# A change to a kernel

A Trainium2 kernel in raw Bass. Each change is traced through the code before it is run; then its result is given, and at the end why.

## The inputs

From the reference program:

~~~python
D_MODEL = 1024
BATCH = 1
SEQ = 1024
DEPTH = 2
CTX_LEN = 256
GRID_W = 64
Q_BLOCK = 128
ROPE_BASE = 10000.0
EPS = 1e-6
GQA_HEADS = 8
GQA_KV_HEADS = 2
GQA_HEAD_DIM = 64
MLA_HEADS = 8
MLA_Q_RANK = 256
MLA_KV_RANK = 128
MLA_NOPE_DIM = 64
MLA_ROPE_DIM = 32
MLA_V_DIM = 64
ATTN_WIDTH = GQA_HEADS * GQA_HEAD_DIM + MLA_HEADS * MLA_V_DIM
ATTN_SPLITS = (GQA_HEADS * GQA_HEAD_DIM, GQA_KV_HEADS * GQA_HEAD_DIM, GQA_KV_HEADS * GQA_HEAD_DIM,
               MLA_Q_RANK, MLA_KV_RANK, MLA_ROPE_DIM, ATTN_WIDTH)
ATTN_IN = (GQA_HEADS + 2 * GQA_KV_HEADS) * GQA_HEAD_DIM + MLA_Q_RANK + MLA_KV_RANK + MLA_ROPE_DIM + ATTN_WIDTH
HY_WIDTH = D_MODEL
HY_ORDER = 2
HY_SHORT = 3
HY_BANDS = 16
HY_EMB = 1 + 2 * HY_BANDS
HY_FFN = 64
HY_FAST_DECAY = 0.3
HY_SLOW_DECAY = 1.5
HY_DECAY_TARGET = 1e-2
CONV_CH = D_MODEL // 2
CONV_WIDTH = 31
SB_HEADS = 8
SB_HEAD_DIM = 64
SB_WIDTH = SB_HEADS * SB_HEAD_DIM
EV_IN = 2 * CONV_CH + 3 * SB_WIDTH
EV_OUT_IN = CONV_CH + SB_WIDTH
def setup_inputs(seed=0):
    out = dict(first_inputs(seed))
    for name, value in second_inputs(seed + 1).items():
        if name != "x":
            out[name + "_2"] = value
    return out
def setup_inputs(seed=0):
    import zlib
    import numpy as np
    out = dict(_drawn_inputs(seed))
    spreads = {}
    factors = {'attn_q_norm': 5.718,
     'attn_k_norm': 7.489,
     'mla_q_norm': 6.615,
     'hy_conv_b': 17.534,
     'hy_freq': 4.135,
     'ev_dw_b_2': 3.386,
     'ev_ln_b_2': 4.556,
     'ev_q_g_2': 3.668,
     'ev_k_g_2': 5.114,
     'od_rg_b_2': 25.375,
     'od_ig_b_2': 8.0,
     'hy_ffn_b2': 3.209}
    for name, (base, spread) in spreads.items():
        noise = np.random.default_rng([zlib.crc32(name.encode()), seed]).standard_normal(out[name].shape)
        drawn = base * np.exp(spread * noise) if base else spread * noise
        out[name] = __import__('jax').numpy.asarray(drawn.astype(out[name].dtype))
    for name, factor in factors.items():
        out[name] = (out[name] * factor).astype(out[name].dtype)
    return out
~~~

## The kernel

This version passes the check below. Parts that the changes do not touch are left out, as marked.

~~~python
from contextlib import ExitStack
import math
import numpy as np
import concourse.bass as bass
from concourse import mybir
F32 = mybir.dt.float32
I32 = mybir.dt.int32
ALU = mybir.AluOpType
ACT = mybir.ActivationFunctionType
AX = mybir.AxisListType
P = 128
D = 1024
KT = D // P
L = 1024
# ... lines 15 to 35 left out
def signals(n):
    return n + START
def tools(nc, ctx, tag):
    used, fresh = [], []
    def sb(name, shape, dt=F32):
        return ctx.enter_context(nc.sbuf_tensor(f"{tag}_{name}", shape, dt))
    def pb(name, shape, dt=F32):
        return ctx.enter_context(nc.psum_tensor(f"{tag}_{name}", shape, dt))
    def sem(name, software=False):
        if software:
            fresh.append(nc.alloc_semaphore(f"{tag}_{name}"))
            return fresh[-1]
        used.append(ctx.enter_context(nc.semaphore(f"{tag}_{name}")))
        return used[-1]
# ... lines 50 to 73 left out
class Chain:
    def __init__(self, eng, sem, start=0):
        self.eng, self.sem, self.start, self.n = eng, sem, start, 0
    def link(self, ins):
        self.n += 1
        ins.then_inc(self.sem, 1)
        self.eng.wait_ge(self.sem, signals(self.start + self.n))
def stage_constants(nc, d, ident):
    with ExitStack() as ctx:
        sb, pb, sem, begin = tools(nc, ctx, "const")
# ... lines 84 to 91 left out
EXPERTS = GROUPS * PER_GROUP
# ... lines 93 to 104 left out
        sb, pb, sem, begin = tools(nc, ctx, "mod")
# ... lines 106 to 214 left out
def attention_project(nc, tag, d, ident, src, n_tiles, key0, vec, with_queries):
# ... lines 216 to 232 left out
    with ExitStack() as ctx:
        sb, pb, sem, begin = tools(nc, ctx, tag)
# ... lines 235 to 255 left out
        turn = pb("turn", [P, 2, 4, P])
# ... lines 257 to 638 left out
def stage_attention(nc, d, ident, ahead):
# ... lines 640 to 648 left out
    with ExitStack() as ctx:
        sb, pb, sem, begin = tools(nc, ctx, "att")
# ... lines 651 to 653 left out
        nmax, total, inv = sb("nmax", [P, 2]), sb("total", [P, 2]), sb("inv", [P, 4])
# ... lines 655 to 657 left out
        turn = pb("turn", [P, 2, 4, P])
# ... lines 659 to 682 left out
        with nc.Block() as block:
# ... lines 684 to 753 left out
            def _(dve):
# ... lines 755 to 758 left out
                def body(n, more):
# ... lines 760 to 766 left out
                    def invert(j):
                        dve.wait_ge(expd, signals(n * PAIR + (j + 1)))
                        dve.wait_ge(o_done, signals(n * PAIR + max(j - 3, 0)))
                        nc.vector.reciprocal(inv[:, j % 4:j % 4 + 1], total[:, j % 2:j % 2 + 1]).then_inc(inverted, 1)
# ... lines 771 to 774 left out
                    def normalise(c):
# ... lines 776 to 780 left out
                        for u in range(2):
                            j = 2 * c + u
                            nc.vector.tensor_scalar(o[:, s, j % TT, :], turn[:, bank("back", c), 0, u * HD:(u + 1) * HD],
                                                    inv[:, j % 4:j % 4 + 1], None, ALU.mult).then_inc(o_done, 1)
# ... lines 785 to 800 left out
            def _(pe):
# ... lines 802 to 817 left out
                def body(n, shared, following):
# ... lines 819 to 828 left out
                    def turn_probs(j, g):
                        emptied("probs", j, g)
                        k, m = KGROUPS[g]
                        for a in range(m):
                            last = nc.tensor.transpose(turn[:, bank("probs", j, g), a, :], probs[:, j % 2, (k + a) * P:(k + a + 1) * P],
# ... lines 834 to 844 left out
                    def back(c):
                        pe.wait_ge(oT_out, signals(n * COUPLES + (c + 1)))
                        emptied("back", c)
                        for u in range(2):
                            mm = nc.tensor.matmul(turn[:, bank("back", c), 0, u * HD:(u + 1) * HD], oT[:, c % 2, u * P:(u + 1) * P],
# ... lines 850 to 881 left out
def rows_of(n, s, slots=2):
    return bass.ds(n * (slots * P) + s * P, P)
# ... lines 884 to 893 left out
def three_parts(eng, n_tiles, front, ahead, middle, back, after, prepare=None):
    pairs = n_tiles // 2
    def pair(n, more):
        front(n + 1, 0)
        ahead(n + 1, 1)
# ... lines 899 to 902 left out
        if more:
            ahead(n + 2, 0)
# ... lines 905 to 909 left out
    ahead(1, 0)
# ... lines 911 to 942 left out
    sb, _, sem, _ = tools(nc, ctx, f"{tag}_early")
# ... lines 944 to 948 left out
def project_out(nc, tag, ident, src, gate, w, gain, resid, dst, final_w=None, norm=None, route=None, early=None, ahead=None):
    S = 2
    planes = len(src.shape) == 3
    with ExitStack() as ctx:
        sb, pb, sem, begin = tools(nc, ctx, tag)
# ... lines 954 to 979 left out
        turn = pb("turn", [P, 2, 4, P])
        acc = pb("acc", [P, 2, NC])
        logits = turn[:, 0, 0, :].rearrange("p (t e) -> p t e", e=EXPERTS)
# ... lines 983 to 989 left out
        begin(ahead[1] if ahead is not None else ())
        with nc.Block() as block:
            @block.sync
            def _(sp):
# ... lines 994 to 1027 left out
                if ahead is not None:
                    ahead[0](sp)
# ... lines 1030 to 1067 left out
            def _(act):
                def front(n, s):
# ... lines 1070 to 1072 left out
                    nc.scalar.activation(aT[:, s, 0:4, :], turn[:, 0, :, :], ACT.Copy).then_inc(aT_act, 1)
# ... lines 1074 to 1104 left out
            def _(dve):
# ... lines 1106 to 1111 left out
                def front(n, s):
# ... lines 1113 to 1115 left out
                    nc.vector.tensor_copy(aT[:, s, 4:KT, :], turn[:, 1, :, :]).then_inc(aT_dve, 1)
# ... lines 1117 to 1173 left out
            def _(pe):
                pe.sem_inc(product, 2 * S)
                pe.sem_inc(turned, 2 * S)
                def front(n, s):
# ... lines 1178 to 1183 left out
                    for half, emptied in enumerate((aT_act, aT_dve)):
                        pe.wait_ge(emptied, signals(t))
                        for j in range(4):
                            kt = half * 4 + j
                            last = nc.tensor.transpose(turn[:, half, j, :], tile[:, kt * P:(kt + 1) * P], ident[:, :])
# ... lines 1189 to 1200 left out
                def turn_normed(n, s):
                    t = n * S + s
                    pe.wait_ge(normed, signals(t + 1))
                    if route is not None and isinstance(n, int) and (n, s) == (TT // S - 1, S - 1):
# ... lines 1205 to 1229 left out
PH = 4
CCH = 256
PASSES = 2 * D // CCH
MT = L // PH // P
TILES = PH * MT
QP = D // CCH
TAPS = 3
def stage_hyena_project(nc, d, ident, hT, svec, early, conv):
    CH_TILES = D // P
    with ExitStack() as ctx:
        sb, pb, sem, begin = tools(nc, ctx, "hyp")
# ... lines 1241 to 1249 left out
        turn = pb("turn", [P, 2, 4, P])
# ... lines 1251 to 1262 left out
        with nc.Block() as block:
            @block.sync
            def _(sp):
                def load(i, s):
                    sp.wait_ge(product, signals(i * CH_TILES + (s + 1) * HALF_TILES))
                    sp.dma_start(weights[:, s, :, :], wv[:, :, bass.ds(i * D + s * NC, NC)]).then_inc(w_in[s], 16)
                def store(i, m):
# ... lines 1270 to 1272 left out
                    quarter, c = m * P // CCH, m * P % CCH
                    dst = d["parts"][bass.ds(i * QP + quarter, 1), :, c:c + P].rearrange("a (t p) c -> p (a t) c", p=P)
# ... lines 1275 to 1315 left out
            def _(act):
                def centre(i, m):
# ... lines 1318 to 1321 left out
                    nc.scalar.activation(u[:, s, :], acc[:, s, :], ACT.Identity, bias=taps[:, TAPS, bass.ds(q, 1)],
                                         scale=taps[:, 1, bass.ds(q, 1)]).then_inc(centred, 1)
                def empty(i, m):
# ... lines 1325 to 1328 left out
                    nc.scalar.activation(uT[:, s, 0:4, :], turn[:, 0, :, :], ACT.Copy).then_inc(uT_act, 1)
# ... lines 1330 to 1340 left out
            def _(dve):
                def sides_of(i, m):
# ... lines 1343 to 1345 left out
                    nc.vector.scalar_tensor_tensor(u[:, s, 1:L], acc[:, s, 0:L - 1], taps[:, 0, bass.ds(q, 1)], u[:, s, 1:L],
                                                   ALU.mult, ALU.add).then_inc(sides, 1)
                    dve.wait_ge(sides, signals(q + 1))
                    nc.vector.scalar_tensor_tensor(u[:, s, 0:L - 1], acc[:, s, 1:L], taps[:, 2, bass.ds(q, 1)], u[:, s, 0:L - 1],
                                                   ALU.mult, ALU.add).then_inc(conved, 1)
                def empty(i, m):
# ... lines 1352 to 1355 left out
                    nc.vector.tensor_copy(uT[:, s, 4:TT, :], turn[:, 1, :, :]).then_inc(uT_dve, 1)
# ... lines 1357 to 1364 left out
                nc.vector.tensor_copy(taps[:, :, :].rearrange("p j q -> p (j q)"), turn[:, 0, 0, 0:(TAPS + 1) * COLS])\
# ... lines 1366 to 1381 left out
            def _(pe):
# ... lines 1383 to 1392 left out
                def turning(i, m):
                    q = i * CH_TILES + m
                    pe.wait_ge(conved, signals(q + 3))
                    for half, emptied in enumerate((uT_act, uT_dve)):
                        pe.wait_ge(emptied, signals(q))
                        for j in range(4):
                            t = half * 4 + j
                            last = nc.tensor.transpose(turn[:, half, j, :], u[:, m % 2, t * P:(t + 1) * P], ident[:, :])
# ... lines 1401 to 1407 left out
                nc.tensor.transpose(turn[:, 0, 0, 0:rows], tap_rows[:, :], ident[0:rows, 0:rows]).then_inc(taps_turned, 1)
# ... lines 1409 to 1435 left out
    sb, _, sem, _ = tools(nc, ctx, "hyp_early")
# ... lines 1437 to 1446 left out
class Filter:
    def __init__(self, nc, ctx):
        sb, _, sem, _ = tools(nc, ctx, "lc_early")
        self.fwd = sb("fwd", [P, MT, PH + 1, 2, MT * P])
        self.hid = sb("hid", [HY_FFN + 1, TILES, P])
        self.w3 = sb("w3", [HY_FFN + 1, PASSES, 2, CCH])
        self.negt, self.deltas, self.ones = sb("negt", [P, TILES]), sb("deltas", [P, CCH]), sb("ones", [P, P])
# ... lines 1454 to 1456 left out
def load_filter(sp, d, conv):
    w3v = d["hy_ffn_w3"][0].rearrange("k (o v q c) -> o v k q c", o=2, v=2, c=CCH)
    b3v = d["hy_ffn_b3"].rearrange("a (o v q c) -> o v a q c", o=2, v=2, c=CCH)
# ... lines 1460 to 1465 left out
    sp.dma_start(conv.deltas[:, :], row(d["k_deltas"][0:CCH], P)).then_inc(conv.deltas_in, 16)
    sp.dma_start(conv.fwd[:, :, :, :, :], d["k_fwd"]).then_inc(conv.mats_in, 16)
def stage_long_conv(nc, d, conv):
    with ExitStack() as ctx:
        sb, pb, sem, begin = tools(nc, ctx, "lc")
# ... lines 1471 to 1484 stand in the diff
        x_bank = [pb(f"x_bank{b}", [P, 2, CCH]) for b in range(PH)]
        y_bank = [pb(f"y_bank{b}", [P, MT, CCH]) for b in range(2)]
        n_bank = pb("n_bank", [P, NC])
        u_in, part_in, z_out, f_made, u_made, k_made = (
            sem(n) for n in ("u_in", "part_in", "z_out", "f_made", "u_made", "k_made"))
        x_copied = [sem(f"x_copied{b}") for b in range(PH)]
# ... lines 1491 to 1497 stand in the diff
        conv_done = sem("conv_done")
# ... lines 1499 to 1507 stand in the diff
            return buf[:, :, :].rearrange("p (t r) c -> p t r c", r=PH)
        def passes(eng, prologue, body):
            prologue()
            with eng.Fori(0, PASSES - 2) as i:
                body(i, True, True)
            body(PASSES - 2, True, False)
            body(PASSES - 1, False, False)
        def u_copied(i, ft):
            return i * COPIES + (MT + ft + 1)
        def k_copied(j, ft):
            return j * COPIES + (ft + 1)
        def turn(engine, even_sum, odd_sum, even_diff, odd_diff, out, way):
            tt = engine.tensor_tensor
            tt(out[:, 0, :, :], even_sum, odd_sum, ALU.add)
            tt(out[:, 2, :, :], even_sum, odd_sum, ALU.subtract)
            for k, re, im in ((way, ALU.subtract, ALU.add), (4 - way, ALU.add, ALU.subtract)):
                tt(out[:, k, 0, :], even_diff[:, 0, :], odd_diff[:, 1, :], re)
                last = tt(out[:, k, 1, :], even_diff[:, 1, :], odd_diff[:, 0, :], im)
            return last
        begin()
        with nc.Block() as block:
            @block.sync
            def _(sp):
# ... lines 1531 to 1543 stand in the diff
                    if more:
                        sp.dma_start(tiled(part), tokens(i + (QP + 1))).then_inc(part_in, 16)
                passes(sp, lambda: None, body)
            @block.tensor
            def _(pe):
# ... lines 1549 to 1558 stand in the diff
                                         start=True, stop=True).then_inc(f_made, 1)
                def gather(out, terms):
                    for n, (m, x) in enumerate(terms):
                        mm = nc.tensor.matmul(out, m, x, start=(n == 0), stop=(n == len(terms) - 1))
                    return mm
                def transform(parts, copied, done):
                    for ft in range(MT):
                        f = slice(ft * P, (ft + 1) * P)
                        for b in range(PH):
                            pe.wait_ge(x_copied[b], signals(copied(ft)))
                            for cs in range(2):
                                last = gather(x_bank[b][:, cs, :], [
                                    (fwd[:, t, m, mcs, f], x(t)) for m, mcs, x in parts(b, cs) for t in range(MT)])
                            last.then_inc(done, 1)
                def u_parts(r, cs):
                    return [(r, cs, lambda t: u[:, t * PH + r, :])]
                def k_parts(b, cs):
                    def at(r, v):
                        return lambda t: filt[:, t * PH + r, v, :]
                    if b in (0, 2):
                        return [(b, cs, at(b, cs))]
                    if b == 1:
                        return [(1, cs, at(1, cs)), (3, cs, at(3, cs))]
                    return [(1, cs, at(1, 1 - cs)), (PH, cs, at(3, 1 - cs))]
# ... lines 1583 to 1588 stand in the diff
                    gather(n_bank[:, 0:CCH], [(ones[:, :], total[:, t, :]) for t in range(NF)]).then_inc(normed, 1)
                def prologue():
                    pe.wait_ge(w3_sums, signals(3))
                    pe.wait_ge(ones_ready, signals(2))
                    filters(0, range(NF))
# ... lines 1594 to 1620 stand in the diff
            @block.scalar
            def _(act):
                def load_deltas(j):
                    act.dma_start(deltas[:, :], row(d["k_deltas"][bass.ds(j * CCH, CCH)], P)).then_inc(deltas_in, 16)
                def decays(j):
                    act.wait_ge(deltas_in, signals(j * 16 + 16))
                    act.wait_ge(filt_ready, signals(j * NF))
                    for t in range(NF):
                        nc.scalar.activation(decay[:, t, :], deltas[:, :], ACT.Exp, scale=negt[:, t:t + 1]).then_inc(decayed, 1)
                def sizes(j):
                    for n in range(SUMS):
                        act.wait_ge(filt_ready, signals(j * NF + (2 * n + 2)))
                        act.wait_ge(totalled, signals(j * SUMS + max(n - 1, 0)))
# ... lines 1634 to 1639 stand in the diff
                def k_copies(j):
                    act.wait_ge(vk_ready, signals(j * MT))
                    copies(j, k_made, xk)
                def prologue():
                    act.wait_ge(w3_in, signals(16 * 10))
                    decays(0)
                    sizes(0)
# ... lines 1647 to 1662 stand in the diff
                passes(act, prologue, body)
            @block.vector
            def _(dve):
                tt = nc.vector.tensor_tensor
                def filters(j, tiles):
                    dve.wait_ge(k_made, signals(j * NX))
                    dve.wait_ge(totalled, signals(j * SUMS))
                    for t in tiles:
                        dve.wait_ge(f_made, signals(j * NF + (t + 1)))
                        dve.wait_ge(decayed, signals(j * NF + (t + 1)))
                        made = tt(filt[:, t, :, :], x_bank[t % PH][:, :, :],
                                  decay[:, t, :].unsqueeze(1).to_broadcast([P, 2, CCH]), ALU.mult)
                        if t == 0:
                            made.then_inc(first_sum, 1)
                            dve.wait_ge(first_sum, signals(j * FIX + 1))
                            tt(first[:, :], filt[0:1, 0, 0, :], filt[0:1, 0, 1, :], ALU.add).then_inc(first_sum, 1)
                            dve.wait_ge(first_sum, signals(j * FIX + 2))
                            for v in range(2):
                                made = nc.vector.tensor_scalar(filt[0:1, 0, v, :], first[:, :], 0.5, None, ALU.mult)
                        made.then_inc(filt_ready, 1)
                def totals(j, part):
                    dve.wait_ge(normed, signals(j))
                    for n in part:
                        dve.wait_ge(sized, signals(j * SUMS + (n + 1)))
                        tt(total[:, 2 * n:2 * n + 2, :], mag[:, n % 2, :, 0, :], mag[:, n % 2, :, 1, :],
                           ALU.max).then_inc(totalled, 1)
# ... lines 1689 to 1696 stand in the diff
                def inverse_size(j):
                    dve.wait_ge(size_kept, signals(j + 1))
                    for b in range(2):
                        dve.wait_ge(y_scaled[b], signals(j * (PH // 2)))
                    nc.vector.reciprocal(rnorm[:, :], size[:, :]).then_inc(rn_made, 1)
                def keep_size(j):
                    dve.wait_ge(rn_made, signals(j))
                    nc.vector.tensor_copy(size[:, :], n_bank[:, 0:CCH]).then_inc(size_kept, 1)
# ... lines 1705 to 1711 stand in the diff
                    dve.wait_ge(k_steps, signals(j * MT + (ft + 1)))
                    turn(nc.vector, ktmp[:, 0, :, :], x[:, 1, :, :], ktmp[:, 1, :, :], x[:, 3, :, :],
                         vk[:, ft, :, :, :], 1).then_inc(vk_ready, 1)
                def prologue():
                    filters(0, range(NF))
                    totals(0, range(SUMS))
                    tap(0)
                    keep_size(0)
                    for ft in range(MT):
                        k_butterfly(0, ft)
                    filters(1, range(NF))
                    totals(1, range(SUMS))
# ... lines 1724 to 1763 stand in the diff
                        keep_size(i + 2)
                passes(dve, prologue, body)
            @block.gpsimd
            def _(pool):
                tt = nc.gpsimd.tensor_tensor
                def body(i, more, ahead):
# ... lines 1770 to 1780 left out
def stage_even_project(nc, d, ident, hT, early):
# ... lines 1782 to 1784 left out
    with ExitStack() as ctx:
        sb, pb, sem, begin = tools(nc, ctx, "evp")
# ... lines 1787 to 1800 left out
        turn = acc[:, 4:6, :].rearrange("p b (c n) -> p b c n", n=P)
# ... lines 1802 to 1806 left out
        gate_made, value_made, sigmoid, gated, tapped = (
            sem(n) for n in ("gate_made", "value_made", "sigmoid", "gated", "tapped"))
# ... lines 1809 to 1818 left out
        with nc.Block() as block:
# ... lines 1820 to 1848 left out
            def _(pe):
# ... lines 1850 to 1859 left out
                for ct in range(CT):
                    last = nc.tensor.transpose(turn[:, 0, ct, 0:CONV_W], tap_rows[:, ct * P:(ct + 1) * P],
                                               ident[0:CONV_W, 0:CONV_W])
                last.then_inc(tap_turned, 1)
                for ct in range(CT):
                    for slot, bank, made, used in ((1, 0, gate_made, sigmoid), (0, 2, value_made, gated)):
                        pe.wait_ge(w_in[slot], signals(16))
                        pe.wait_ge(used, signals(ct))
                        channels(bank, slot, ct).then_inc(made, 1)
# ... lines 1869 to 1887 left out
                for t in range(TT):
# ... lines 1889 to 1894 left out
                    if t == 0:
                        pe.wait_ge(tapped, signals(CT * CONV_W))
                    if t >= 2:
                        pe.wait_ge(ln_read, signals(t - 1))
                    for ct in range(CT):
                        last = nc.tensor.transpose(turn[:, t % 2, ct, :], conv[:, ct, t * P:(t + 1) * P], ident[:, :])
# ... lines 1901 to 1954 left out
            def _(dve):
                def gate(ct):
                    dve.wait_ge(value_made, signals(ct + 1))
                    dve.wait_ge(sigmoid, signals(ct + 1))
                    if ct >= 2:
                        dve.wait_ge(tapped, signals((ct - 1) * CONV_W))
# ... lines 1961 to 1963 left out
                def convolve(ct, a, b):
                    for j in range(a, b):
# ... lines 1966 to 1972 left out
                        ins.then_inc(tapped, 1)
                        dve.wait_ge(tapped, signals(ct * CONV_W + j + 1))
# ... lines 1975 to 1982 left out
                nc.vector.tensor_copy(taps[:, :, :], turn[:, 0, :, 0:CONV_W]).then_inc(taps_ready, 1)
# ... lines 1984 to 2000 left out
                for t in range(TT):
                    s = t % 2
                    link = Chain(dve, ln_steps, t * LN_STEPS).link
                    dve.wait_ge(ln_turned, signals(t + 1))
                    x = turn[:, s, :, :].rearrange("p c n -> p (c n)")
# ... lines 2006 to 2010 left out
                    nc.vector.tensor_scalar(ln[:, s, :], x, mv[:, s, 0:1], rstd[:, s, :], ALU.subtract, ALU.mult)\
# ... lines 2012 to 2016 left out
    sb, _, sem, _ = tools(nc, ctx, "evp_early")
# ... lines 2018 to 2026 left out
def stage_stick_breaking(nc, d, ident, ahead):
    STEPS = PAIRS * TT
    with ExitStack() as ctx:
        sb, pb, sem, begin = tools(nc, ctx, "sba")
# ... lines 2031 to 2036 left out
        after, barred = sb("after", [P, P]), sb("barred", [P, P])
        oT, o = sb("oT", [P, 2, P]), sb("o", [P, 2, TT, P])
        scores = pb("scores", [P, 2, L])
        turn = pb("turn", [P, 2, 4, P])
# ... lines 2041 to 2053 left out
        begin(ahead[1])
        with nc.Block() as block:
            @block.sync
            def _(sp):
# ... lines 2058 to 2067 left out
                ahead[0](sp)
# ... lines 2069 to 2081 left out
            def _(act):
# ... lines 2083 to 2089 left out
                def empty(u):
                    if u >= 2:
                        act.wait_ge(weighted, signals(u - 1))
                    for a, (h, k, m) in enumerate(groups(u)):
                        at = turns_before(u) + a
                        act.wait_ge(turned, signals(at + 1))
                        nc.scalar.activation(weightT[:, u % 2, h, k:k + m, :], turn[:, at % 2, 0:m, :], ACT.Copy).then_inc(emptied, 1)
# ... lines 2097 to 2144 left out
            def _(pe):
# ... lines 2146 to 2161 left out
                def turn_weights(u):
                    pe.wait_ge(weighed, signals(u + 1))
                    for i, (h, k, m) in enumerate(groups(u)):
# ... lines 2165 to 2167 left out
                        for a in range(m):
                            c = L - keys(u) + (k + a) * P
                            last = nc.tensor.transpose(turn[:, at % 2, a, :], weight[:, u % 2, h, c:c + P], ident[:, :])
# ... lines 2171 to 2205 left out
def stage_recurrence(nc, d, ident, hT, gain, resid, dst, norm, route):
# ... lines 2207 to 2209 left out
    with ExitStack() as ctx:
        sb, pb, sem, begin = tools(nc, ctx, "lru")
# ... lines 2212 to 2222 left out
        px, py, pr, pi = (pb(n, [P, 2, NC]) for n in ("px", "py", "pr", "pi"))
# ... lines 2224 to 2226 left out
        x_made, y_made, centred, conv_steps, conved, gelued, gates_made = (
            sem(n) for n in ("x_made", "y_made", "centred", "conv_steps", "conved", "gelued", "gates_made"))
# ... lines 2229 to 2268 left out
        with nc.Block() as block:
            @block.sync
            def _(sp):
                def load(i, m):
                    at = i * (SL * P) + m * P
                    for v, base in enumerate((D, 0)):
                        sp.dma_start(weights[:, m, v, :, :], wv[:, :, bass.ds(at + base, P)]).then_inc(w_in[m], 16)
                    for v, w in enumerate(("od_rg_w_2", "od_ig_w_2")):
                        sp.dma_start(gate_w[:, m, v, :], d[w][0, bass.ds(i * SL + m, 1), :, :].rearrange("a k j -> k (a j)"))\
# ... lines 2278 to 2330 left out
            def _(pe):
# ... lines 2332 to 2337 left out
                def front(i, m):
# ... lines 2339 to 2343 left out
                    multiply(py, m, 1).then_inc(y_made, 1)
# ... lines 2345 to 2400 left out
            def _(act):
# ... lines 2402 to 2405 left out
                def front(i, m):
                    q = i * SL + m
                    act.wait_ge(x_made, signals(q + 1))
                    if not (isinstance(i, int) and q < 2):
                        act.wait_ge(gates_made, signals(q - 1))
                        act.wait_ge(driven, signals(q - 1))
                    nc.scalar.activation(xc[:, m % 2, :], flat(px), ACT.Identity, bias=cols[:, 0, bass.ds(q, 1)],
                                         scale=taps[:, LRU_W - 1, bass.ds(q, 1)]).then_inc(centred, 1)
                    act.wait_ge(y_made, signals(q + 1))
# ... lines 2415 to 2563 left out
MAX_PER = L // MB
PARTS = 3
def moe_route(nc, d, tag, ident, scores_in, dest, gate, tokens, owners, changes, room, load_first, outer):
    with ExitStack() as ctx:
        sb, pb, sem, begin = tools(nc, ctx, tag)
# ... lines 2569 to 2583 left out
        more = sb("more", [P, EXPERTS, MAX_PER])
# ... lines 2585 to 2717 left out
def moe_blocks(nc, d, tag, ident, layer, tokens, vecs, owners, changes, w1, w3, w2, w_in, resid, resid_rows, resid_in):
    S = 2
    with ExitStack() as ctx:
        sb, pb, sem, begin = tools(nc, ctx, tag)
# ... lines 2722 to 2729 left out
        turn = pb("turn", [P, 2, 4, P])
# ... lines 2731 to 2739 left out
        y_made, y_act, y_dve = sem("y_made"), sem("y_act"), sem("y_dve")
# ... lines 2741 to 2754 left out
        with nc.Block() as block:
            @block.sync
            def _(sp):
# ... lines 2758 to 2764 left out
                def up_weights(t, experts):
                    for m, made in enumerate((h1_made, h3_made)):
                        sp.wait_ge(made, signals(t))
                        refill(m, experts)
                def down_weights(t, experts):
                    sp.wait_ge(y_made, signals(t))
# ... lines 2771 to 2801 left out
            def _(dve):
                def column(n, s):
                    dve.wait_ge(x_in[s], n * 16)
                    nc.vector.tensor_copy(token[:, s:s + 1], tokens[:, bass.ds(n * S + s, 1)]).then_inc(token_ready, 1)
# ... lines 2806 to 2820 left out
                def turn_hidden(n, s):
                    b = n * S + s
                    dve.wait_ge(hid_turned, signals(b + 1))
                    dve.wait_ge(y_made, signals(b))
                    nc.vector.tensor_copy(hidT[:, :, :], hturn[:, :, :]).then_inc(hidT_ready, 1)
                def result(n, s):
                    dve.wait_ge(y_made, signals(n * S + (s + 1)))
# ... lines 2828 to 2849 left out
            def _(act):
# ... lines 2851 to 2864 left out
                def result(n, s):
                    b = n * S + s
                    act.wait_ge(y_made, signals(b + 1))
# ... lines 2868 to 2886 left out
            def _(pe):
# ... lines 2888 to 2896 left out
                def up(n, s, m):
                    b = n * S + s
                    w, out, made, used = ((w1, h1, h1_made, silued), (w3, h3, h3_made, gated))[m]
# ... lines 2900 to 2908 left out
                    mm.then_inc(made, 1)
# ... lines 2910 to 2916 left out
                def down(n, s):
# ... lines 2918 to 2927 left out
                    mm.then_inc(y_made, 1)
# ... lines 2929 to 2943 left out
def load_part(sp, d, layer, dst, m, one, new=None):
# ... lines 2945 to 2947 left out
def moe_combine(nc, d, tag, ident, y, x, x_in, dst, gain, dest, gate, norm=None):
    S = 4
    with ExitStack() as ctx:
        sb, pb, sem, begin = tools(nc, ctx, tag)
# ... lines 2952 to 2973 left out
        with nc.Block() as block:
# ... lines 2975 to 2986 left out
            def _(pool):
                def gather(t):
# ... lines 2989 to 2991 left out
                    for a in range(TOP):
                        pool.indirect_dma_start(y[:, s, a, :], None, d["y_rows"],
                                                bass.IndirectOffsetOnAxis(ap=dest[:, a, t:t + 1], axis=0)).then_inc(y_in[s], 16)
# ... lines 2995 to 3110 left out
        sb, _, sem, _ = tools(nc, ctx, f"moe{layer}")
# ... lines 3112 to 3148 left out
def constants():
# ... lines 3150 to 3159 left out
    inv = waves.reshape(MT * P, PH, 2, MT, P).transpose(4, 3, 1, 2, 0) / L
# ... lines 3161 to 3179 left out
def program(nc, d):
# ... lines 3181 to 3186 left out
    with ExitStack() as ctx:
# ... lines 3188 to 3192 left out
        with ExitStack() as outer:
            conv = Filter(nc, outer)
            with nc.sbuf_tensor("hy_hT", [P, KT, L], F32) as hT, ExitStack() as inner:
                hyp_early, hyp_ahead = hyena_weights(nc, d, inner)
                with ExitStack() as inmost:
                    early, ahead = weights_ahead(nc, inmost, "ao", d["attn_w_out"][0])
# ... lines 3199 to 3203 left out
        with nc.sbuf_tensor("ev_hT", [P, KT, L], F32) as hT, ExitStack() as inner:
# ... lines 3205 to 3210 left out
        with nc.sbuf_tensor("od_hT", [P, KT, L], F32) as hT:
            with ExitStack() as inner:
                early, ahead = weights_ahead(nc, inner, "eo", d["ev_out_w_2"][0])
# ... lines 3214 to 3231 left out
~~~

## The check

Each version is built for the chip and then run in the instruction-level simulator with its race detector on. The run must end, and the outputs must be finite and agree with the reference within bounds. A version can fail by a data race, a semaphore race, a deadlock, NaN or inf, wrong values, a read of memory that it has not written, or a refusal by the build. The simulator fills memory that was never written with NaN and refuses most reads of bytes that still belong to an earlier tile.

## Change 1, to the kernel above

~~~diff
--- before.py
+++ after.py
@@ -1471,14 +1471,15 @@
         fwd, hid, w3, negt, deltas, ones = conv.fwd, conv.hid, conv.w3, conv.negt, conv.deltas, conv.ones
         mats_in, deltas_in, w3_in, w3_sums, ones_ready = conv.mats_in, conv.deltas_in, conv.w3_in, conv.w3_sums, conv.ones_ready
         inv = sb("inv", [P, MT, PH, 2, MT * P])
-        skip, skip_in = sb("skip", [1, PASSES * CCH]), sem("skip_in")
+        skip = sb("skip", [1, CCH])
         decay, mag = sb("decay", [P, TILES, CCH]), sb("mag", [P, 2, 2, 2, CCH])
         filt = sb("filt", [P, TILES, 2, CCH])
         first, extra = sb("first", [1, CCH]), sb("extra", [1, CCH])
         total, size, rnorm = sb("total", [P, TILES, CCH]), sb("size", [P, CCH]), sb("rnorm", [P, CCH])
         u, part = sb("u", [P, TILES, CCH]), sb("part", [P, TILES, CCH])
         xu, xk = sb("xu", [P, MT, PH, 2, CCH]), sb("xk", [P, MT, PH, 2, CCH])
-        tmp, ktmp = sb("tmp", [P, PH, 2, CCH]), sb("ktmp", [P, 2, 2, CCH])
+        tmp, work = sb("tmp", [P, PH, 2, CCH]), sb("work", [P, PH, 2, CCH])
+        ktmp = tmp[:, 0:2, :, :]
         vk = sb("vk", [P, MT, PH, 2, CCH])
         z = sb("z", [P, MT, PH, 2, CCH])
         y = sb("y", [P, 2, MT, CCH])
@@ -1491,7 +1492,7 @@
         decayed, filt_ready, first_sum, totalled, normed, rn_made, size_kept, extra_made, tapped = (
             sem(n) for n in ("decayed", "filt_ready", "first_sum", "totalled", "normed", "rn_made", "size_kept",
                              "extra_made", "tapped"))
-        sized = sem("sized")
+        sized, skip_in, xu_read = sem("sized"), sem("skip_in"), sem("xu_read")
         u_steps, k_steps, vk_ready, z_made, y_made = (
             sem(n) for n in ("u_steps", "k_steps", "vk_ready", "z_made", "y_made"))
         y_scaled = [sem(f"y_scaled{b}") for b in range(2)]
@@ -1499,9 +1500,12 @@
         NF, NX = TILES, MT * PH
         SUMS = NF // 2
         COPIES = 2 * MT
-        U_STEPS = 7
+        U_STEPS = 6
         FIX = 2
         skips = d["hy_skip"].rearrange("a o c -> a (o c)")
+        z_last = filt[:, :, :, :].rearrange("p (m r) v c -> p m r v c", r=PH)
+        def product_of(i):
+            return z_last if isinstance(i, int) and i == PASSES - 1 else z
         def tokens(plane):
             return d["parts"][bass.ds(plane, 1), :, :].rearrange("a (t p r) c -> p (a t) r c", p=P, r=PH)
         def tiled(buf):
@@ -1531,13 +1535,19 @@
                 def load_u(i):
                     sp.wait_ge(u_made, signals(i * NX))
                     sp.dma_start(tiled(u), tokens(i)).then_inc(u_in, 16)
-                sp.dma_start(skip[:, :], skips).then_inc(skip_in, 16)
+                def load_skip(j):
+                    sp.wait_ge(tapped, signals(j))
+                    sp.dma_start(skip[:, :], skips[:, bass.ds(j * CCH, CCH)]).then_inc(skip_in, 16)
+                load_skip(0)
                 load_u(0)
                 sp.dma_start(tiled(part), tokens(QP)).then_inc(part_in, 16)
                 sp.dma_start(inv[:, :, :, :, :], d["k_inv"]).then_inc(mats_in, 16)
+                load_skip(1)
                 def body(i, more, ahead):
                     if more:
                         load_u(i + 1)
+                    if ahead:
+                        load_skip(i + 2)
                     sp.wait_ge(conv_done, signals(i * PH + PH))
                     sp.dma_start(tokens(i + QP), tiled(part)).then_inc(z_out, 16)
                     sp.wait_ge(z_out, signals(i * 16 + 16))
@@ -1549,10 +1559,9 @@
                 def filters(j, tiles):
                     for t in tiles:
                         b = t % PH
-                        if t < PH:
-                            if not isinstance(j, int) or j:
-                                pe.wait_ge(x_copied[b], signals(j * COPIES - MT))
-                        else:
+                        if not isinstance(j, int) or j:
+                            pe.wait_ge(x_copied[b], signals(j * COPIES - (MT if t < PH else 0)))
+                        if t >= PH:
                             pe.wait_ge(filt_ready, signals(j * NF + (t - PH + 1)))
                         nc.tensor.matmul(x_bank[b][:, :, :].rearrange("p v c -> p (v c)"), hid[:, t, :],
                                          w3[:, bass.ds(j, 1), :, :].rearrange("k a v c -> k (a v c)"),
@@ -1583,6 +1592,12 @@
                 def k_transform(j):
                     pe.wait_ge(tapped, signals(j + 1))
                     transform(k_parts, lambda ft: k_copied(j, ft) - 1, k_made)
+                def u_transform(j):
+                    pe.wait_ge(u_in, signals(j * 16 + 16))
+                    transform(u_parts, lambda ft: u_copied(j, ft) - 1, u_made)
+                def tiles_gone(j):
+                    for b in range(PH):
+                        pe.wait_ge(filt_ready, signals(j * NF + (b + 1)))
                 def norm(j):
                     pe.wait_ge(totalled, signals(j * SUMS + SUMS))
                     pe.wait_ge(size_kept, signals(j))
@@ -1594,27 +1609,30 @@
                     norm(0)
                     pe.wait_ge(mats_in, signals(32))
                     k_transform(0)
-                    filters(1, range(NF))
+                    filters(1, range(PH))
+                    tiles_gone(1)
+                    u_transform(0)
+                    filters(1, range(PH, NF))
                     norm(1)
                 def body(i, more, ahead):
                     if more:
                         pe.wait_ge(filt_ready, signals(i * NF + 2 * NF))
-                    pe.wait_ge(u_in, signals(i * 16 + 16))
-                    transform(u_parts, lambda ft: u_copied(i, ft) - 1, u_made)
-                    if more:
                         k_transform(i + 1)
                     if ahead:
                         filters(i + 2, range(PH))
+                        tiles_gone(i + 2)
+                    if more:
+                        u_transform(i + 1)
+                    if ahead:
+                        filters(i + 2, range(PH, NF))
                     pe.wait_ge(z_made, signals(i * MT + MT))
                     for r in range(PH):
-                        if ahead and r == 1:
-                            filters(i + 2, range(PH, NF))
                         if ahead and r == PH - 1:
                             norm(i + 2)
                         pe.wait_ge(y_scaled[r % 2], signals(i * (PH // 2) + r // 2))
                         for t in range(MT):
                             last = gather(y_bank[r % 2][:, t, :], [
-                                (inv[:, ft, r, cs, t * P:(t + 1) * P], z[:, ft, r, cs, :])
+                                (inv[:, ft, r, cs, t * P:(t + 1) * P], product_of(i)[:, ft, r, cs, :])
                                 for ft in range(MT) for cs in range(2)])
                         last.then_inc(y_made, 1)
                 passes(pe, prologue, body)
@@ -1634,6 +1652,8 @@
                         nc.scalar.activation(mag[:, n % 2, :, :, :], filt[:, 2 * n:2 * n + 2, :, :], ACT.Abs).then_inc(sized, 1)
                 def copies(n, made, dst):
                     for ft in range(MT):
+                        if made is u_made and not (isinstance(n, int) and n == 0):
+                            act.wait_ge(xu_read, signals(n * MT + (ft + 1 - MT)))
                         for b in range(PH):
                             act.wait_ge(made, signals(n * NX + (ft * PH + b + 1)))
                             nc.scalar.activation(dst[:, ft, b, :, :], x_bank[b][:, :, :], ACT.Copy).then_inc(x_copied[b], 1)
@@ -1647,16 +1667,16 @@
                     act.wait_ge(decayed, signals(NF))
                     load_deltas(1)
                     k_copies(0)
+                    copies(0, u_made, xu)
                     decays(1)
                     sizes(1)
                 def body(i, more, ahead):
                     if ahead:
                         act.wait_ge(decayed, signals(i * NF + 2 * NF))
                         load_deltas(i + 2)
-                    act.wait_ge(z_made, signals(i * MT))
-                    copies(i, u_made, xu)
                     if more:
                         k_copies(i + 1)
+                        copies(i + 1, u_made, xu)
                     if ahead:
                         decays(i + 2)
                         sizes(i + 2)
@@ -1689,8 +1709,8 @@
                 def tap(j):
                     dve.wait_ge(normed, signals(j + 1))
                     dve.wait_ge(tapped, signals(j))
-                    dve.wait_ge(skip_in, signals(16))
-                    tt(extra[:, :], n_bank[0:1, 0:CCH], skip[:, bass.ds(j * CCH, CCH)], ALU.mult).then_inc(extra_made, 1)
+                    dve.wait_ge(skip_in, signals(j * 16 + 16))
+                    tt(extra[:, :], n_bank[0:1, 0:CCH], skip[:, :], ALU.mult).then_inc(extra_made, 1)
                     dve.wait_ge(extra_made, signals(j + 1))
                     tt(filt[0:1, 0, :, :], filt[0:1, 0, :, :], extra[:, :].unsqueeze(1).to_broadcast([1, 2, CCH]),
                        ALU.add).then_inc(tapped, 1)
@@ -1705,7 +1725,8 @@
                 def k_butterfly(j, ft):
                     x = xk[:, ft, :, :, :]
                     dve.wait_ge(x_copied[PH - 1], signals(k_copied(j, ft)))
-                    dve.wait_ge(z_made, signals(j * MT))
+                    if not (isinstance(j, int) and j == 0):
+                        dve.wait_ge(z_made, signals((j - 1) * MT + (ft + 1)))
                     dve.wait_ge(vk_ready, signals(j * MT + ft))
                     tt(ktmp[:, 0, :, :], x[:, 0, :, :], x[:, 2, :, :], ALU.add)
                     tt(ktmp[:, 1, :, :], x[:, 0, :, :], x[:, 2, :, :], ALU.subtract).then_inc(k_steps, 1)
@@ -1724,40 +1745,55 @@
                     tap(1)
                     inverse_size(0)
                     keep_size(1)
+                def spectra(i, ft):
+                    link = Chain(dve, u_steps, i * (MT * U_STEPS) + ft * U_STEPS).link
+                    x, k, w = xu[:, ft, :, :, :], vk[:, ft, :, :, :], work[:, :, :, :]
+                    dve.wait_ge(x_copied[PH - 1], signals(u_copied(i, ft)))
+                    dve.wait_ge(vk_ready, signals(i * MT + (ft + 1)))
+                    dve.wait_ge(z_made, signals(i * MT + ft))
+                    tt(tmp[:, 0:2, :, :], x[:, 0:2, :, :], x[:, 2:4, :, :], ALU.add)
+                    tt(tmp[:, 2:4, :, :], x[:, 0:2, :, :], x[:, 2:4, :, :], ALU.subtract).then_inc(xu_read, 1)
+                    dve.wait_ge(xu_read, signals(i * MT + (ft + 1)))
+                    link(turn(nc.vector, tmp[:, 0, :, :], tmp[:, 1, :, :], tmp[:, 2, :, :], tmp[:, 3, :, :], w, 1))
+                    link(tt(tmp[:, :, :, :], w, k, ALU.mult))
+                    tt(w[:, :, 0, :], w[:, :, 0, :], k[:, :, 1, :], ALU.mult)
+                    link(tt(w[:, :, 1, :], w[:, :, 1, :], k[:, :, 0, :], ALU.mult))
+                    link(tt(tmp[:, :, 0, :], tmp[:, :, 0, :], tmp[:, :, 1, :], ALU.subtract))
+                    link(tt(tmp[:, :, 1, :], w[:, :, 0, :], w[:, :, 1, :], ALU.add))
+                    tt(w[:, 0:2, :, :], tmp[:, 0:2, :, :], tmp[:, 2:4, :, :], ALU.add)
+                    link(tt(w[:, 2:4, :, :], tmp[:, 0:2, :, :], tmp[:, 2:4, :, :], ALU.subtract))
+                    if product_of(i) is z:
+                        dve.wait_ge(y_made, signals(i * PH))
+                    turn(nc.vector, w[:, 0, :, :], w[:, 1, :, :], w[:, 2, :, :], w[:, 3, :, :], product_of(i)[:, ft, :, :, :], 3)\
+                        .then_inc(z_made, 1)
                 def body(i, more, ahead):
-                    for ft in range(MT):
-                        link = Chain(dve, u_steps, i * (MT * U_STEPS) + ft * U_STEPS).link
-                        x, k = xu[:, ft, :, :, :], vk[:, ft, :, :, :]
-                        dve.wait_ge(x_copied[PH - 1], signals(u_copied(i, ft)))
-                        tt(tmp[:, 0:2, :, :], x[:, 0:2, :, :], x[:, 2:4, :, :], ALU.add)
-                        link(tt(tmp[:, 2:4, :, :], x[:, 0:2, :, :], x[:, 2:4, :, :], ALU.subtract))
-                        link(turn(nc.vector, tmp[:, 0, :, :], tmp[:, 1, :, :], tmp[:, 2, :, :], tmp[:, 3, :, :], x, 1))
-                        dve.wait_ge(vk_ready, signals(i * MT + (ft + 1)))
-                        link(tt(tmp[:, :, :, :], x, k, ALU.mult))
-                        tt(x[:, :, 0, :], x[:, :, 0, :], k[:, :, 1, :], ALU.mult)
-                        link(tt(x[:, :, 1, :], x[:, :, 1, :], k[:, :, 0, :], ALU.mult))
-                        link(tt(tmp[:, :, 0, :], tmp[:, :, 0, :], tmp[:, :, 1, :], ALU.subtract))
-                        link(tt(tmp[:, :, 1, :], x[:, :, 0, :], x[:, :, 1, :], ALU.add))
-                        tt(x[:, 0:2, :, :], tmp[:, 0:2, :, :], tmp[:, 2:4, :, :], ALU.add)
-                        link(tt(x[:, 2:4, :, :], tmp[:, 0:2, :, :], tmp[:, 2:4, :, :], ALU.subtract))
-                        dve.wait_ge(y_made, signals(i * PH))
-                        turn(nc.vector, x[:, 0, :, :], x[:, 1, :, :], x[:, 2, :, :], x[:, 3, :, :], z[:, ft, :, :, :], 3)\
-                            .then_inc(z_made, 1)
+                    last = isinstance(i, int) and i == PASSES - 1
+                    if not last:
+                        spectra(i, 0)
+                    if more:
+                        k_butterfly(i + 1, 0)
                     if ahead:
                         filters(i + 2, range(PH))
+                    if not last:
+                        spectra(i, 1)
+                    if more:
+                        k_butterfly(i + 1, 1)
+                    if ahead:
                         filters(i + 2, range(PH, NF))
                     dve.wait_ge(rn_made, signals(i + 1))
                     for r in range(PH):
+                        if more and not ahead and r == 2:
+                            spectra(i + 1, 0)
                         if ahead and 0 < r <= 2:
                             totals(i + 2, range((r - 1) * PH // 2, r * PH // 2))
-                        if more and r >= PH - MT:
-                            k_butterfly(i + 1, r - (PH - MT))
                         if ahead and r == PH - 1:
                             tap(i + 2)
                         dve.wait_ge(y_made, signals(i * PH + (r + 1)))
                         dve.wait_ge(conv_done, signals(i * PH + max(r - 1, 0)))
                         tt(y[:, r % 2, :, :], y_bank[r % 2][:, :, :], rnorm[:, :].unsqueeze(1).to_broadcast([P, MT, CCH]),
                            ALU.mult).then_inc(y_scaled[r % 2], 1)
+                    if more and not ahead:
+                        spectra(i + 1, 1)
                     if more:
                         inverse_size(i + 1)
                     if ahead:
~~~

### Trace

**Step 1. The hunks, in order.**
- Storage: `skip` goes from [1, 2048] to [1, 256]; `ktmp` becomes a view of the first half of `tmp`; `work` [P, 4, 2, 256] is new.
- Semaphores: `skip_in` moves and `xu_read` is new. `U_STEPS` goes from 7 to 6. `z_last` is a view of `filt`, and `product_of(i)` picks it when i is the integer 7.
- SP: `load_skip(j)` loads one slice per pass, behind `tapped`.
- PE `filters`: the wait on `x_copied` now covers every tile, with two thresholds.
- PE: `u_transform` and `tiles_gone` are new. The u transform of pass i+1 now stands between the two halves of `filters(i + 2)`, and in the prologue between the halves of `filters(1)`.
- ACT: `copies` of u waits on `xu_read`. The prologue issues `copies(0, u_made, xu)` before `decays(1)`; the body issues `copies(i + 1, ...)` before `decays(i + 2)`.
- DVE `tap`: the threshold on `skip_in` becomes per pass.
- DVE `k_butterfly`: it waits on `z_made` per ft.
- DVE: `spectra` replaces the inline loop, and the body is re-ordered.

**Step 2. Space and shapes.** Per partition, `work` adds 4·2·256·4 = 8192 bytes, `ktmp` gives back 4096, and `skip` gives back 8192 − 1024 = 7168. The net is 3072 bytes less. `z_last` splits the 8 tiles of `filt` as (m r) with r = 4, giving [P, 2, 4, 2, 256], the shape of `z`. No new PSUM tensor appears, and no refusal follows from these lines.

**Step 3. Constants and pass order.** PASSES = 2·1024/256 = 8, MT = 2, PH = 4, NF = 8, NX = 8, SUMS = 4, COPIES = 4. `passes` runs the prologue, then i = 0..5 with (True, True), then 6 with (True, False), then 7 with (False, False). Below, START is dropped, since `signals` adds it to every threshold alike.

**Step 4. Skip loading.** `load_skip(0)` needs `tapped` at 0, and `tap(0)` waits for `skip_in` at 16. `load_skip(1)` needs `tapped` at 1, so the buffer is overwritten only after `tap(0)` has read it: `tapped` is raised by an add that waits on `extra_made`. `tap(1)` waits for 32. In a middle trip, i = 2 loads slice 4 after `tapped` reaches 4, and `tap(4)` waits for 80. The order on this buffer is closed by those waits.

**Step 5. Counts on x_copied.** Each bank receives k ft0, k ft1, u ft0, u ft1 per pass. For j = 1, `filters` tiles 0..3 wait for 1·4 − 2 = 2, which means both k copies of pass 0; tiles 4..7 wait for 4, both u copies as well. `u_transform(0)` uses `u_copied(0, ft) - 1`, that is 2 and 3, so it does not itself protect the filter tiles 0..3 just written into the same four banks. `tiles_gone(1)` is there for that: it waits for `filt_ready` at 9, 10, 11, 12 before the u transform overwrites the banks. The counts agree; what each of those waits needs in turn is still open.

**Step 6. PE prologue by hand.** `filters(0, range(NF))`, `norm(0)` and `k_transform(0)` run, leaving `k_made` at 8. `filters(1, range(PH))` issues four matmuls once `x_copied` is 2 in each bank, and `f_made` goes to 12. Then `tiles_gone(1)` executes

`pe.wait_ge(filt_ready, signals(j * NF + (b + 1)))`

with b = 0: `filt_ready` ≥ 9. `u_transform(0)` follows in the program, so no increment of `u_made` happens before this wait is met.

**Step 7. DVE prologue by hand.** After pass 0's filters, totals, tap, size and butterflies, `filt_ready` is at 8. `k_butterfly(0, ft)` needs k copies only, and its new `z_made` wait is skipped for j = 0. `filters(1, range(NF))` then waits for `k_made` ≥ 8 and `totalled` ≥ 4, both reached. At t = 0 it waits for `f_made` ≥ 9, which PE has supplied, and for

`dve.wait_ge(decayed, signals(j * NF + (t + 1)))`

which is `decayed` ≥ 9. Only after that can `made.then_inc(filt_ready, 1)` raise `filt_ready` to 9.

**Step 8. ACT prologue by hand.** `decays(0)` raises `decayed` to 8 and `sizes(0)` follows. The wait for `decayed` ≥ 8 passes, `load_deltas(1)` is issued, and `k_copies(0)` runs. Next stands the added `copies(0, u_made, xu)`. For n = 0 the `xu_read` wait is skipped, and for ft = 0, b = 0 it executes

`act.wait_ge(made, signals(n * NX + (ft * PH + b + 1)))`

which is `u_made` ≥ 1. `decays(1)`, the source of `decayed` = 9, stands after it. The Trainium skill's overview gives each engine its own instruction stream, and its PSUM page calls the ScalarE queue strict FIFO, so `decays(1)` cannot pass the blocked wait.

**Step 9. Do these waits close a ring?** ACT waits for `u_made` 1, which comes only from PE's `u_transform(0)`. PE waits for `filt_ready` 9, which comes from DVE's `filters(1)` tile 0. DVE waits for `decayed` 9, which comes from ACT's `decays(1)`, behind ACT's own wait. The ring is ACT → PE → DVE → ACT.

Could another place supply one of the three? In the printed lines, `u_made` is raised only through `transform(u_parts, ..., u_made)`, `decayed` only in `decays`, and `filt_ready` only in DVE's `filters`. The pool body is left out after its header, but it runs inside the stage's pass work and nothing printed gives it these semaphores. In the earlier version the ring was open: `decays(1)` directly followed `k_copies(0)`, and PE's u transform came only in the body. The new order moved the u copies ahead of the decays while making the u transform depend on tiles that need those decays.

**Step 10. The steady body.** It has the same shape: ACT issues `copies(i + 1, u_made, xu)` before `decays(i + 2)`, while PE has `tiles_gone(i + 2)` before `u_transform(i + 1)`. At i = 0, `filt_ready` 17 needs `decayed` 17, behind u copies that need `u_made` 9. The body would stick too if the prologue did not.

**Step 11. Remaining places, briefly.** `xu` is copied again only after `xu_read`: for n = 1, ft = 0 the threshold is 1, so pass 0's read of plane 0 is done. `spectra` links six times per ft, matching `U_STEPS` = 6. `z_last` in pass 7 writes `filt`; the last reader, `k_transform(7)`, must have finished for `k_butterfly(7, ft)`, hence `vk_ready` 15, to be reached. None of these is met before the ring, since the prologue never ends.

Before the stall, the only new accesses are the skip loads and butterflies of pass 0 into `tmp`, which has no earlier user in this stage. No race precedes the hang there.

**Step 12. Weighing.** The ring in step 9 depends on no timing: every schedule brings ACT to `u_made` ≥ 1, PE to `filt_ready` ≥ 9 and DVE to `decayed` ≥ 9. The forecast is a deadlock in the prologue of `stage_long_conv`, ranked above anything in the later passes, which are not reached.

Verdict before the run: it deadlocks (chance of passing: 3 in 100).

### Result

The version deadlocked.

~~~text
DeadlockException: Deadlock detected!
simulate(): machine quiescent with 19 timeline(s) still parked — deadlock:
  core 0 I-21276: parked on SemWait { wait: SyncWait { sync_type: semaphore, id: 151, ant_name: Some("lc_u_made"), wait_mode: sem_ge_reg, wait_value: None, wait_reg: Some("SP_tmp_8431") }, receive_overhead_ns: 0 }
  core 0 I-8579: parked on SemWait { wait: SyncWait { sync_type: semaphore, id: 144, ant_name: Some("lc_filt_ready"), wait_mode: sem_ge_imm, wait_value: Some(10), wait_reg: None }, receive_overhead_ns: 12 }
  core 0 I-9094: parked on SemWait { wait: SyncWait { sync_type: semaphore, id: 151, ant_name: Some("lc_u_made"), wait_mode: sem_ge_imm, wait_value: Some(2), wait_reg: None }, receive_overhead_ns: 8 }
  core 0 I-9366: parked on SemWait { wait: SyncWait { sync_type: semaphore, id: 145, ant_name: Some("lc_decayed"), wait_mode: sem_ge_imm, wait_value: Some(10), wait_reg: None }, receive_overhead_ns: 7 }
[cut]
~~~

## Trying a fix

Step 9's ring: `lc_u_made` 2, `lc_filt_ready` 10 and `lc_decayed` 10 are its 1, 9, 9 plus START; the cut message agrees. Decays must precede u copies, sizes follow them, also in step 10's body. Separately, `spectra` reuses `tmp` without awaiting the latest butterfly's reads.

~~~diff
--- before.py
+++ after.py
@@ -1668,6 +1668,6 @@
                     load_deltas(1)
                     k_copies(0)
+                    decays(1)
                     copies(0, u_made, xu)
-                    decays(1)
                     sizes(1)
                 def body(i, more, ahead):
@@ -1677,7 +1677,9 @@
                     if more:
                         k_copies(i + 1)
+                    if ahead:
+                        decays(i + 2)
+                    if more:
                         copies(i + 1, u_made, xu)
                     if ahead:
-                        decays(i + 2)
                         sizes(i + 2)
                 passes(act, prologue, body)
@@ -1734,4 +1736,5 @@
                     turn(nc.vector, ktmp[:, 0, :, :], x[:, 1, :, :], ktmp[:, 1, :, :], x[:, 3, :, :],
                          vk[:, ft, :, :, :], 1).then_inc(vk_ready, 1)
+                    dve.wait_ge(vk_ready, signals(j * MT + (ft + 1)))
                 def prologue():
                     filters(0, range(NF))
~~~

`decays` needs only the previous pass's tiles, so `decayed` can rise, DVE frees the first four tiles, and PE runs the u transform. `sizes` stays behind the copies because the later tiles need `x_copied`. The added `vk_ready` wait names an increment just issued, so it cannot block. No count or space changes. The residual risk is a race in the re-ordered last passes or in the left-out pool body; a pass is likely. Chance of passing: 84 in 100.

The patched version passed the check.

The patched version passed, so the prologue and the steady body both ran; it was not run on a chip. The patch cures the ring and keeps the early u transform and the shared `tmp`. The u copies now start behind all eight `decays` of the next pass, though `tiles_gone` needs only the first four of them. `decays` also waits for its slice of `deltas`, which `load_deltas` requests earlier on the same engine, so it needs more than the previous pass's tiles. The third hunk, the wait after each butterfly, was never tested alone, so the run does not prove that it was needed.

## Why change 1 failed

The rule, from the code with the skill's statement that each engine has its own stream and ScalarE is strict FIFO: an engine cannot reach an increment behind its own unmet wait. Before the change `decays(1)` directly followed `k_copies(0)`, and PE's u transform waited for no tile that needed later decays. A chip would hang too; the skill's hang guide names unsatisfiable semaphore waits as a cause.

The trace in hindsight. The forecast was right. Steps 6 to 9 decided it, and they hold.

Step 11 is false in "hence `vk_ready` 15": for pass 7, 15 marks ft 0 only and 16 marks both. What puts all of `k_transform(7)` before the first write to `z_last` is the wait of `k_butterfly(7, 1)` on bank 3, issued before `spectra(7, 0)` on the same engine.

The failing run settles the ring in the prologue only. Step 10's ring in the body was never reached there; the patched version, with the decays moved ahead in both places, ran through both.

Step 11 never tested `ktmp` sharing `tmp` between `k_butterfly(i + 1, 0)` and `spectra(i, 1)`: the latter waits for `vk_ready` 2i + 2 only, while that butterfly's last operation raises it to 2i + 3. The patched version waits for each butterfly's own increment directly after it. That is no part of the ring, since the hang comes before any `spectra`. Step 9 noted the left-out pool body and did not need it.

To carry over. When a change moves one engine's work ahead of a later block, list what that work waits for and follow each producer back; if the chain ends in the block it was moved ahead of, and nothing else can supply the awaited count, no schedule can run it.
